# A change to a kernel

A Trainium2 kernel in Tile. Each change is traced through the code before it is run; then its result is given, and at the end why.

## The inputs

From the reference program:

~~~python
D_MODEL = 1024
BATCH = 1
SEQ = 256
DEPTH = 2
POOL_WINDOWS = (2, 4, 8, 16)
POOL_GROUPS = len(POOL_WINDOWS)
POOL_GROUP_DIM = D_MODEL // POOL_GROUPS
POOL_WIDTH = POOL_GROUPS * POOL_GROUP_DIM
ATTN_GROUPS = ((128, 1), (512, 4), (2048, 16))
HEADS_PER_GROUP = 4
N_HEADS = HEADS_PER_GROUP * len(ATTN_GROUPS)
HEAD_DIM = D_MODEL // 8
ATTN_WIDTH = N_HEADS * HEAD_DIM
ATTN_OUT = HEADS_PER_GROUP * HEAD_DIM
Q_BLOCK = 64
NEG_INF = -1e30
N_BUCKETS = 32
MAX_DISTANCE = 1024
D_FF = ((8 * D_MODEL // 3 + 255) // 256) * 256
CONV_WIDTH = 3
EPS = 1e-6
SPLITS = [int(s) for s in np.cumsum([POOL_WIDTH, ATTN_WIDTH, ATTN_WIDTH, ATTN_WIDTH, D_MODEL])]
IN_WIDTH = POOL_WIDTH + 3 * ATTN_WIDTH + 2 * D_MODEL
N_EVEN = (DEPTH + 1) // 2
N_ODD = DEPTH // 2
HGRN_DIM = D_MODEL // 2
HGRN_HEAD_DIM = 128
HGRN_HEADS = HGRN_DIM // HGRN_HEAD_DIM
HGRN_CHUNK = 64
S5_DIM = D_MODEL - HGRN_DIM
S5_GROUP = 16
S5_GROUPS = S5_DIM // S5_GROUP
S5_STATE = 64
S5_DT_MIN = 1e-3
def setup_inputs(seed=0):
    out = dict(first_inputs(seed))
    for name, value in second_inputs(seed + 1).items():
        if name != "x":
            out[name + "_2"] = value
    return out
def setup_inputs(seed=0):
    import zlib
    import numpy as np
    out = dict(_drawn_inputs(seed))
    spreads = {}
    factors = {'pool_scale': 2.943,
     'conv_b': 5.437,
     'norm_mix_g_2': 2.71,
     'norm_ffn_g_2': 2.87,
     'final_norm_g_2': 8.29,
     'hgrn_norm_g_2': 6.321,
     's5_a_re_2': 64.0,
     's5_a_im_2': 32.088,
     's5_log_dt_2': 31.768,
     's5_b_re_2': 43.904,
     's5_b_im_2': 45.08,
     's5_c_re_2': 44.056,
     's5_c_im_2': 44.656,
     's5_b_glu_2': 8.0,
     'mla_q_norm_g_2': 8.0,
     'mla_kv_norm_g_2': 8.0,
     'ffn_conv_b_2': 4.167}
    for name, (base, spread) in spreads.items():
        noise = np.random.default_rng([zlib.crc32(name.encode()), seed]).standard_normal(out[name].shape)
        drawn = base * np.exp(spread * noise) if base else spread * noise
        out[name] = __import__('jax').numpy.asarray(drawn.astype(out[name].dtype))
    for name, factor in factors.items():
        out[name] = (out[name] * factor).astype(out[name].dtype)
    return out
~~~

## The kernel

This version passes the check below. Parts that the changes do not touch are left out, as marked.

~~~python
import math
from contextlib import ExitStack
import numpy as np
import concourse.bass as bass
import concourse.tile as tile
from concourse import mybir
from concourse.masks import make_identity
F32 = mybir.dt.float32
F32R = mybir.dt.float32r
I32 = mybir.dt.int32
AF = mybir.ActivationFunctionType
ALU = mybir.AluOpType
# ... lines 13 to 15 left out
S = 256
D = 1024
FF = 2816
NF = FF // 128
# ... lines 20 to 48 left out
def _t5_buckets(rel):
    n = -rel
    half = 16
# ... lines 52 to 82 left out
def build(tc, A, O, stop=None):
# ... lines 84 to 86 left out
    with es:
        cp = pool(name="cp", bufs=1)
        wp = pool(name="wp", bufs=3)
        ap_ = pool(name="ap", bufs=2)
# ... lines 91 to 94 left out
        sp = stage.enter_context(tc.tile_pool(name="m1", bufs=2))
# ... lines 96 to 102 left out
        ident = cp.tile([128, 128], F32, name="ident")
# ... lines 104 to 113 left out
        nc.scalar.dma_start(out=edge, in_=A["edge"])
        nc.scalar.dma_start(out=cmask, in_=A["cmask"])
        nc.scalar.dma_start(out=freq, in_=A["freq"])
# ... lines 117 to 130 stand in the diff
            nc.tensor.matmul(out, lhsT=a[1], rhs=b[0], start=False, stop=stop)
        def bank(tag="mm"):
            return pp.tile([128, 512], F32, tag=tag, name="ps_" + tag, bufs={"mm": 4, "aux": 3, "sm": 1}[tag])
        def pair(t):
# ... lines 135 to 149 stand in the diff
        class Norm:
            def __init__(self, gain):
                self.g = gain
                self.X = split_pair("x")
                self.acc = ap_.tile([128, 2, S], F32, tag="acc", name="acc", bufs=1)
            def feed(self, k0, n):
                for k in range(k0, k0 + n):
                    nc.scalar.activation(self.X[0][:, k, :], h[:, k, :], AF.Copy, scale=self.g[:, k:k + 1])
                    nc.vector.scalar_tensor_tensor(
                        out=self.X[1][:, k, :], in0=h[:, k, :], scalar=self.g[:, k:k + 1],
                        in1=self.X[0][:, k, :].bitcast(F32), op0=ALU.mult, op1=ALU.subtract)
                self.squares(h, self.acc, k0, n)
# ... lines 162 to 171 left out
            def finish(self, perm=False):
                self.rs = rms_cols(self.acc, D, perm)
                self.rb = spread(self.rs)
        def sums(acc, nh, perm=False):
# ... lines 176 to 182 left out
        def rms_cols(acc, dim, perm=False, nh=2):
# ... lines 184 to 187 left out
            rs = ap_.tile([128, 4], F32, tag="rs", name="rs")
            nc.gpsimd.tensor_tensor(rs[:, :n], ms[:, :n], nhalf[:, :n], op=ALU.pow)
            return rs
        def spread(rs):
# ... lines 192 to 196 left out
            rb = ap_.tile([128, S], F32, tag="rb", name="rb")
# ... lines 198 to 215 left out
        for j in range(4):
            tr = ap_.tile([128, 768], F32, tag="hl", name="tr", bufs=4)
            for dst, row, off, st, n in ((0, j, 1, 2, 256), (256, 4 + j, 511, 1, 128),
                                         (384, 8 + j, 766, 1, 128), (512, j, 0, 2, 256)):
                src = bass.AP(tensor=sc0.tensor, offset=sc0.offset + row * 1024 + off, ap=[[st, 128], [1, n]])
                nc.gpsimd.dma_start(out=tr[:, dst:dst + n], in_=src)
            for a in (0, 384):
# ... lines 223 to 231 stand in the diff
            nc.vector.tensor_tensor(up[:, :, 8:264], ps, bc2(rb), op=ALU.mult)
            cur = up
            for lev, (a, b) in enumerate(((-1, 0), (-1, 1), (-2, 2), (-4, 4))[:gi + 1]):
                mg = (0, 1, 3, 7)[gi] if lev == 0 else ((0, 0, 2, 6)[gi] if lev == 1 else ((0, 0, 0, 4)[gi] if lev == 2 else 0))
                nx = sp.tile([128, 2, 272], F32, tag="pw", name="pw")
                lo, hi = 8 - mg, 264 + mg
                nc.gpsimd.tensor_tensor(nx[:, :, lo:hi], cur[:, :, lo + a:hi + a], cur[:, :, lo + b:hi + b], op=ALU.add)
                cur = nx
            e0 = sum(v - 1 for v in WIN[:gi])
            nl, nr = w // 2, w // 2 - 1
            eb = lambda a, n: edge[:, a:a + n].unsqueeze(1).to_broadcast([128, 2, n])
            nc.gpsimd.tensor_tensor(cur[:, :, 8:8 + nl], cur[:, :, 8:8 + nl], eb(e0, nl), op=ALU.mult)
            if nr:
# ... lines 245 to 252 stand in the diff
        def pool_proj(l, gi, P, po):
            ps = chunkA(A["w_pool"][l, gi], P, nk=2)
            for m in range(2):
                k = 2 * gi + m
                sc = V("pscale_%d" % l, k)
                nc.scalar.activation(po[0][:, k, :], ps[:, m, :], AF.Copy, scale=sc)
                nc.vector.scalar_tensor_tensor(out=po[1][:, k, :], in0=ps[:, m, :], scalar=sc,
                                               in1=po[0][:, k, :].bitcast(F32), op0=ALU.mult, op1=ALU.subtract)
# ... lines 261 to 272 stand in the diff
        par = [lambda t, i=i: t.rearrange("p (k c) -> p c k", c=2)[:, i, :] for i in range(2)]
        ckv = lambda t: t.rearrange("p (c k) -> p c k", c=2)
        kcv = lambda t: t.rearrange("p (k c) -> p c k", c=2)
        def v_group(l, g, X, rs, qkv):
            pss = chunkB([A["w_v"][l, g, c] for c in range(2)], X, nat if g == 0 else par)
            for t in range(2):
                r = rs[:, t:t + 1] if g == 0 else rs[:, 2 + t:3 + t]
# ... lines 280 to 301 left out
        def attention(l, j, qkv, ao):
            base = (j % 2) * 1536
            po = bank("aux")
            for t in range(2):
                T = lambda i: qkv[:, base + i * 256 + t * 128:base + i * 256 + t * 128 + 128]
# ... lines 307 to 325 left out
            nc.scalar.copy(kcv(ao[0][:, j, :]), ckv(po[:, :256]))
            nc.vector.tensor_tensor(kcv(ao[1][:, j, :]), ckv(po[:, :256]), kcv(ao[0][:, j, :].bitcast(F32)),
                                    op=ALU.subtract)
        def gates(l, m, X, rb):
            ps = chunkA(A["w_gate"][l, m], X)
            g = ap_.tile([128, 2, S], F32, tag="gate", name="gate", bufs=3)
            nc.vector.tensor_tensor(g, ps, bc2(rb), op=ALU.mult)
# ... lines 333 to 370 stand in the diff
            v_group(l, 2, X, rs, qkv)
            qk_head(l, 0, X, rb, qkv)
            for j in range(1, 4):
                qk_head(l, j, X, rb, qkv)
                attention(l, j - 1, qkv, ao)
            g = {0: gates(l, 0, X, rb), 1: gates(l, 1, X, rb)}
            attention(l, 3, qkv, ao)
            mg = split_pair("mg")
            for m in range(8):
                merge(l, m, g.pop(m), po, ao, mg)
                if m + 2 < 8:
                    g[m + 2] = gates(l, m + 2, X, rb)
# ... lines 383 to 395 stand in the diff
                a = ag[:, 0, :]
                w = [cw(j)[:, i:i + 1] for j in range(3)]
                j0 = shifts.index(0)
                nc.scalar.activation(c, a, AF.Identity, scale=w[j0], bias=cb[:, i:i + 1])
                for j, sh in enumerate(shifts):
                    if sh < 0:
                        o, s_ = slice(-sh, S), slice(0, S + sh)
                    elif sh > 0:
                        o, s_ = slice(0, S - sh), slice(sh, S)
                    else:
                        continue
                    nc.vector.scalar_tensor_tensor(out=c[:, o], in0=a[:, s_], scalar=w[j], in1=c[:, o],
                                                   op0=ALU.mult, op1=ALU.add)
                nc.scalar.activation(c, c, act)
# ... lines 410 to 424 stand in the diff
            def __init__(self, gf, gm):
                g = ap_.tile([128, 8], F32, tag="gg", name="gg", bufs=1)
# ... lines 427 to 433 stand in the diff
                    t = ap_.tile([128, S], F32, tag="cv", name="hg", bufs=2)
                    nc.gpsimd.tensor_scalar(t, h[:, k, :], self.gf[:, k:k + 1], None, op0=ALU.mult)
                    a = self.acc2[:, k % 2, :]
                    if k < 2:
                        nc.gpsimd.tensor_tensor(a, t, t, op=ALU.mult)
                    else:
                        nc.gpsimd.tensor_tensor(t, t, t, op=ALU.mult)
                        nc.gpsimd.tensor_tensor(a, a, t, op=ALU.add)
            def finish(self):
                r1 = rms_cols(self.acc, D)
                ps = sums(self.acc2, 2)
                r2 = ap_.tile([128, 4], F32, tag="ms", name="r2")
                nc.vector.tensor_tensor(r2[:, 0:2], r1[:, 0:2], r1[:, 0:2], op=ALU.mult)
                nc.vector.tensor_tensor(r2[:, 0:2], r2[:, 0:2], ps[:, 0:2], op=ALU.mult)
                nc.vector.tensor_scalar(r2[:, 0:2], r2[:, 0:2], 1.0 / D, EPS, op0=ALU.mult, op1=ALU.add)
                nc.gpsimd.tensor_tensor(r2[:, 2:4], r2[:, 0:2], nhalf[:, 0:2], op=ALU.pow)
                self.rs = ap_.tile([128, 4], F32, tag="rs", name="rs")
                nc.vector.tensor_tensor(self.rs[:, 0:2], r1[:, 0:2], r2[:, 2:4], op=ALU.mult)
                self.rb = spread(self.rs)
                rb1 = spread(r1)
                for k in range(8):
                    nc.vector.scalar_tensor_tensor(out=h[:, k, :], in0=h[:, k, :], scalar=self.gf[:, k:k + 1],
                                                   in1=rb1, op0=ALU.mult, op1=ALU.mult)
# ... lines 457 to 462 left out
        def cos_sin(cos, sin, th):
            nc.scalar.activation(sin, th, AF.Sin)
            nc.scalar.activation(cos, th, AF.Sin, scale=0.5)
            nc.vector.tensor_tensor(cos, cos, cos, op=ALU.mult)
            nc.vector.tensor_scalar(cos, cos, -2.0, 1.0, op0=ALU.mult, op1=ALU.add)
        class S5:
            def __init__(self):
# ... lines 470 to 479 stand in the diff
                nc.gpsimd.memset(two, 2.0)
                nc.vector.tensor_scalar(ld, ld, 1.0 / math.log(2.0), -160.0, op0=ALU.mult, op1=ALU.max)
                G2(dt, two, ld, op=ALU.pow)
                V2(t0, ar, dt, op=ALU.mult)
                nc.vector.tensor_scalar(t0, t0, 1.0 / math.log(2.0), -160.0, op0=ALU.mult, op1=ALU.max)
                G2(rho, two, t0, op=ALU.pow)
# ... lines 486 to 491 left out
                cs = P[:, 21:37, :].rearrange("p (c k) s -> p c k s", c=2)
# ... lines 493 to 502 left out
                V2(cr, xr, ar, op=ALU.mult)
                V2(t0, xi, ai, op=ALU.mult)
                V2(cr, cr, t0, op=ALU.add)
                V2(cr, cr, den, op=ALU.mult)
                V2(ci, xi, ar, op=ALU.mult)
# ... lines 508 to 567 stand in the diff
            d, lo, half, hg = [t[:, i, :] for i in range(4)]
            nc.vector.tensor_tensor(d, V("lb_0"), V("lb_1"), op=ALU.subtract)
            nc.scalar.activation(d, d, AF.Tanh, scale=0.5)
            nc.vector.tensor_scalar(half, d, -0.25, 0.25, op0=ALU.mult, op1=ALU.add)
            nc.vector.tensor_scalar(lo, d, 0.25, 0.75, op0=ALU.mult, op1=ALU.add)
            nc.vector.tensor_scalar(hg, V("hg"), 0.5, None, op0=ALU.mult)
            return lo, half, hg
        def split(dst, k, src, scale=None, eng=None):
            if scale is None:
                nc.scalar.copy(dst[0][:, k, :], src)
                (eng or nc.gpsimd).tensor_tensor(dst[1][:, k, :], src, dst[0][:, k, :].bitcast(F32), op=ALU.subtract)
            else:
                nc.scalar.activation(dst[0][:, k, :], src, AF.Copy, scale=scale)
# ... lines 581 to 588 stand in the diff
            q, F, P, gs, u = [w1[:, 4 * i:4 * i + 4, :] for i in range(5)]
            o_ = F
            flat = lambda t: t.rearrange("p a b -> p (a b)")
# ... lines 592 to 616 stand in the diff
                nc.scalar.activation(u[:, ut, :], t, AF.Gelu_apprx_tanh)
                split(z, ut, u[:, ut, :])
            def head_in(hd):
                ps = chunkA(A["w_eqf"][hd], X)
                nc.vector.tensor_tensor(q[:, hd, :], ps[:, 0, :], rb, op=ALU.mult)
# ... lines 622 to 627 left out
                for c in range(4):
                    cs = slice(c * 64, c * 64 + 64)
# ... lines 630 to 637 left out
            def head_core(hd):
# ... lines 639 to 641 left out
                st = stt[:, (hd % 2) * 384:(hd % 2) * 384 + 384]
# ... lines 643 to 655 left out
                pd = bank("aux")
# ... lines 657 to 664 left out
                po = bank("aux")
# ... lines 666 to 695 left out
            head_core(3)
            gate(1)
            for i in range(4):
# ... lines 699 to 712 stand in the diff
        def rope_tables():
            pos = ap_.tile([128, S], I32, tag="cv", name="pos", bufs=2)
            nc.scalar.dma_start(out=pos, in_=A["pos"])
            th = ap_.tile([128, 2, S], F32, tag="gate", name="th", bufs=3)
# ... lines 717 to 720 left out
        def rotate(dst, x):
            t = ap_.tile([128, 2, S], F32, tag="gate", name="rt", bufs=3)
            nc.gpsimd.tensor_tensor(t, x, bc2(cs2[:, 1]), op=ALU.mult)
            nc.vector.tensor_tensor(dst, x, bc2(cs2[:, 0]), op=ALU.mult)
# ... lines 725 to 732 stand in the diff
            qr = [w1[:, 16:18, :], w1[:, 18:20, :]]
            kr = w1[:, 20:22, :]
            kraw = w1[:, 22:24, :]
            vv = w2[:, 0:8, :].rearrange("p a b -> p (a b)")
            cq, ckv_ = w2[:, 8:11, :], w2[:, 11:13, :]
            qraw = [w2[:, 14:16, :], w2[:, 16:18, :]]
# ... lines 739 to 741 left out
            dsts = [w2[:, 8:10, :], w2[:, 10:12, :]]
            accq = ap_.tile([128, 2, S], F32, tag="acc", name="accq", bufs=1)
            def low_rank(x, gname, n, dst, dim):
                for k in range(n):
                    split(dst, k, x[:, k, :], scale=V(gname, k))
                a = accq[:, 0, :] if n == 3 else accq[:, 1, :]
                sq = ap_.tile([128, 2, S], F32, tag="sq", name="sq", bufs=1)
                nc.gpsimd.tensor_tensor(a, x[:, 0, :], x[:, 0, :], op=ALU.mult)
                for k in range(1, n):
                    nc.gpsimd.tensor_tensor(sq[:, 0, :], x[:, k, :], x[:, k, :], op=ALU.mult)
# ... lines 752 to 770 stand in the diff
                ps = chunkA(A["w_uq"][c], cq2, nk=3)
                if c < 2:
                    nc.vector.tensor_tensor(qraw[c], ps, bc2(rqb), op=ALU.mult)
                    rotate(qr[c], qraw[c])
                else:
                    nc.vector.tensor_tensor(qn[:, 2 * c - 4:2 * c - 2, :], ps, bc2(rqb), op=ALU.mult)
            qchunk(0)
            qchunk(1)
            for c in range(2):
                pss = chunkB([A["w_uv"][c]], ckv2, nat, nk=2)
                for t in range(2):
                    nc.scalar.activation(vv[:, t * 1024 + c * 512:t * 1024 + c * 512 + 512], pss[t], AF.Copy,
                                         scale=rk[:, t:t + 1])
# ... lines 784 to 787 left out
            def head(hd):
# ... lines 789 to 793 left out
                for t in range(2):
# ... lines 795 to 797 left out
                    for b in range(2):
                        nc.tensor.matmul(ps[:, o:o + n], lhsT=g[r, b, qs], rhs=kr[r, b, 0:n], start=False, stop=b == 1,
                                         tile_position=(32 * i, 0))
# ... lines 801 to 808 left out
                po = bank("aux")
# ... lines 810 to 819 left out
            nn = Norm(V("ffn2_1"))
            project_residual(lambda i: A["w_oo"][i], ao, nn, 1.0)
            return nn
        nm = Norm(V("norm1_0"))
        for i in range(4):
            nm.feed(2 * i, 2)
        for l in range(2):
            nm = mixer(l, nm)
# ... lines 828 to 830 left out
            if l == 0:
                nn = Norm(V("norm1_1"))
            else:
                stage.close()
                sp = stage.enter_context(tc.tile_pool(name="e2", bufs=2))
                s5 = S5()
                lbp = hgrn_params()
# ... lines 838 to 844 stand in the diff
                return
        for l in range(2):
            nm = even_layer(nm, s5, lbp) if l == 0 else odd_layer(nm)
# ... lines 848 to 850 left out
            if l == 0:
                stage.close()
                sp = stage.enter_context(tc.tile_pool(name="o2", bufs=2))
# ... lines 854 to 857 left out
            nn = Norm(V("mix2_1") if l == 0 else V("final2"))
# ... lines 859 to 861 left out
            nm = nn
# ... lines 863 to 865 left out
        nm.finish()
        for i in range(8):
            nc.vector.scalar_tensor_tensor(out=h[:, i, :], in0=h[:, i, :], scalar=V("final2", i), in1=nm.rb,
# ... lines 869 to 877 stand in the diff
    fm = lambda v: v.reshape(-1, 128).T
    vec = np.zeros((128, NVEC), np.float32)
# ... lines 880 to 905 left out
    win = f("w_in")
    q0, k0, v0, gp0, ga0 = 1024, 2560, 4096, 5632, 6656
# ... lines 908 to 910 left out
    up_cols = np.concatenate([np.concatenate([t128(i), FF + t128(i)]) for i in range(NF)])
    both = lambda fn: np.stack([fn(0), fn(1)])
    A["w_u"] = both(lambda l: _tiles(win[l, :, :1024]))
    A["w_qk"] = both(lambda l: _tiles(win[l][:, qk_cols]).reshape(4, 3, 128, 2048))
    tokw = lambda w, nk, n: (w.reshape(w.shape[0] // (128 * nk), nk, 128, w.shape[1] // n, n)
                             .transpose(3, 0, 2, 1, 4).reshape(w.shape[1] // n, w.shape[0] // (128 * nk), 128, nk * n))
# ... lines 917 to 926 stand in the diff
    A["w_eqf"] = _tiles(ew[:, qf_cols])
    A["w_ei"] = tokw(ew[:, 1024:1536], 4, 512)[0]
    A["w_eg"] = _tiles(ew[:, 1536:2048])
    A["w_eu"] = _tiles(ew[:, 2048:2560])
    A["w_glu"] = _tiles(f("s5_w_glu_2")[0])
    A["w_eo"] = _tiles(f("even_w_out_2")[0])
    st = lambda v: v.reshape(16, 128).T
    A["s5_a"] = np.stack([st(f("s5_a_re_2")[0]), st(f("s5_a_im_2")[0]),
                          st(np.repeat(f("s5_log_dt_2")[0][:, None], 64, axis=1))], axis=1)
    def blocks(v):
# ... lines 937 to 940 left out
        return o.reshape(128, 16, 32)
    A["s5_b"] = np.stack([blocks(f("s5_b_re_2")[0]), blocks(f("s5_b_im_2")[0])], axis=1)
    A["s5_c"] = np.stack([blocks(f("s5_c_re_2")[0].transpose(0, 2, 1)),
                          blocks(f("s5_c_im_2")[0].transpose(0, 2, 1))], axis=1)
# ... lines 945 to 951 stand in the diff
    nope = (heads + np.arange(128)[None]).reshape(-1)
    A["w_uq"] = _tiles(f("mla_w_uq_2")[0][:, np.concatenate([x1[0], x2[0], x1[1], x2[1], nope])])
    kvh = np.arange(8)[:, None] * 256
    kcol = (kvh + np.arange(128)[None]).reshape(-1)
    A["w_uk"] = _tiles(f("mla_w_ukv_2")[0][:, kcol])
# ... lines 957 to 968 left out
    A = {k: nc.dram_tensor(k, v.shape, mybir.dt.from_np(v.dtype), kind="ExternalInput").ap() for k, v in arrays.items()}
# ... lines 970 to 975 left out
~~~

## The check

Each version is built for the chip and then run in the instruction-level simulator with its race detector on. The run must end, and the outputs must be finite and agree with the reference within bounds. A version can fail by a data race, a semaphore race, a deadlock, NaN or inf, wrong values, a read of memory that it has not written, or a refusal by the build. The simulator fills memory that was never written with NaN and refuses most reads of bytes that still belong to an earlier tile. Tile gives a tile its slot at its first write; tiles of one tag take their slots in the order in which the code first writes them, while other ready work may be reordered; a deadlock over slots is found when the kernel is built.

## Change 1, to the kernel above

~~~diff
--- before.py
+++ after.py
@@ -117,14 +117,27 @@
         make_identity(nc, ident)
         nc.gpsimd.memset(ones, 1.0)
         nc.gpsimd.memset(nhalf, -0.5)
-        def wload(src, n):
+        class Piece:
+            def __init__(self, raw, c0, n, eng=None):
+                self.c0 = c0
+                self.hi = wp.tile([128, 1024], F32R, tag="whi", name="whi", bufs=4)
+                nc.scalar.copy(self.hi[:, :n], raw[:, c0:c0 + n])
+                self.lo = wp.tile([128, 1024], F32R, tag="wlo", name="wlo", bufs=4)
+                (eng or nc.vector).tensor_tensor(self.lo[:, :n], raw[:, c0:c0 + n], self.hi[:, :n].bitcast(F32),
+                                                 op=ALU.subtract)
+            def at(self, c, n=128):
+                c -= self.c0
+                return self.hi[:, c:c + n], self.lo[:, c:c + n]
+        def fetch(src, n):
             raw = wp.tile([128, 2048], F32, tag="raw", name="raw", bufs=2)
             nc.sync.dma_start(out=raw[:, :n], in_=src)
-            hi = wp.tile([128, 2048], F32R, tag="whi", name="whi", bufs=3)
-            nc.scalar.copy(hi[:, :n], raw[:, :n])
-            lo = wp.tile([128, 2048], F32R, tag="wlo", name="wlo", bufs=3)
-            nc.vector.tensor_tensor(lo[:, :n], raw[:, :n], hi[:, :n].bitcast(F32), op=ALU.subtract)
-            return hi, lo
+            return raw
+        class Chunk:
+            def __init__(self, src, n, eng=None):
+                raw = fetch(src, n)
+                self.p = [Piece(raw, c, min(1024, n - c), eng) for c in range(0, n, 1024)]
+            def at(self, c, n=128):
+                return self.p[c // 1024].at(c, n)
         def mm3(out, a, b, start, stop):
             nc.tensor.matmul(out, lhsT=a[0], rhs=b[0], start=start, stop=False)
             nc.tensor.matmul(out, lhsT=a[0], rhs=b[1], start=False, stop=False)
@@ -135,15 +148,35 @@
             return t.rearrange("p (a b) -> p a b", a=2)
         def bc2(t):
             return t.unsqueeze(1).to_broadcast([128, 2, S])
-        def chunkA(src, X, nk=8, width=256):
-            hi, lo = wload(src, nk * 256)
+        def chunkA(src, X, nk=8):
+            w = Chunk(src, nk * 256)
             ps = bank()
             for m in range(2):
                 for k in range(nk):
-                    s = slice(k * 256 + m * 128, k * 256 + m * 128 + 128)
-                    mm3(ps[:, m * 256:m * 256 + 256], (hi[:, s], lo[:, s]), (X[0][:, k, :], X[1][:, k, :]),
+                    mm3(ps[:, m * 256:m * 256 + 256], w.at((m * nk + k) * 128), (X[0][:, k, :], X[1][:, k, :]),
                         k == 0, k == nk - 1)
             return pair(ps)
+        def chunksA(srcs, X, nk=8, late=2):
+            pss = [bank() for _ in srcs]
+            n = nk * 128
+            P = {}
+            raws = []
+            for c, src in enumerate(srcs):
+                raws.append(fetch(src, 2 * n))
+                P[c, 0] = Piece(raws[c], 0, n)
+                if c == 1:
+                    P[0, 1] = Piece(raws[0], n, n)
+            def part(c, m, k0, k1, p):
+                for k in range(k0, k1):
+                    mm3(pss[c][:, m * 256:m * 256 + 256], p.at((m * nk + k) * 128), (X[0][:, k, :], X[1][:, k, :]),
+                        k == 0, k == nk - 1)
+            for c in range(len(srcs)):
+                part(c, 0, 0, nk - late, P[c, 0])
+            for c in range(len(srcs)):
+                part(c, 0, nk - late, nk, P[c, 0])
+            for c in range(len(srcs)):
+                part(c, 1, 0, nk, P.get((c, 1)) or Piece(raws[c], n, n))
+            return [pair(p) for p in pss]
         def split_pair(name, nk=8, dst=None):
             return (ap_.tile([128, nk, S], F32R, tag="hl", name=name + "h", bufs=4),
                     ap_.tile([128, nk, S], F32R, tag="hl", name=name + "l", bufs=4))
@@ -223,9 +256,8 @@
                 ps = bank("aux")
                 nc.tensor.matmul(ps[:, :384], lhsT=flip, rhs=tr[:, a:a + 384], start=True, stop=True)
                 nc.vector.tensor_copy(tabs[:, j, a:a + 384], ps[:, :384])
-        def pool_group(l, gi, X, rb):
+        def pool_group(l, gi, ps, rb):
             w = WIN[gi]
-            ps = chunkA(A["w_u"][l, gi], X)
             up = sp.tile([128, 2, 272], F32, tag="up", name="up")
             nc.gpsimd.memset(up[:, :, 0:8], 0.0)
             nc.gpsimd.memset(up[:, :, 264:272], 0.0)
@@ -245,8 +277,8 @@
                 nc.gpsimd.tensor_tensor(cur[:, :, 264 - nr:264], cur[:, :, 264 - nr:264], eb(e0 + nl, nr), op=ALU.mult)
             nc.vector.scalar_tensor_tensor(out=cur[:, :, 8:264], in0=cur[:, :, 8:264], scalar=1.0 / w,
                                            in1=up[:, :, 8:264], op0=ALU.mult, op1=ALU.subtract)
-            ph = sp.tile([128, 2, S], F32R, tag="plh", name="plh")
-            pl = sp.tile([128, 2, S], F32R, tag="pll", name="pll")
+            ph = sp.tile([128, 2, S], F32R, tag="plh", name="plh", bufs=3)
+            pl = sp.tile([128, 2, S], F32R, tag="pll", name="pll", bufs=3)
             nc.scalar.copy(ph, cur[:, :, 8:264])
             nc.gpsimd.tensor_tensor(pl, cur[:, :, 8:264], ph.bitcast(F32), op=ALU.subtract)
             return ph, pl
@@ -261,12 +293,11 @@
         def chunkB(srcs, X, toks, nk=4, n=512):
             pss = [bank() for _ in toks]
             for c, src in enumerate(srcs):
-                hi, lo = wload(src, nk * n)
-                for t, tok in enumerate(toks):
-                    for k in range(nk):
-                        kk = c * nk + k
-                        mm3(pss[t][:, :n], (tok(X[0][:, kk, :]), tok(X[1][:, kk, :])),
-                            (hi[:, k * n:k * n + n], lo[:, k * n:k * n + n]),
+                w = Chunk(src, nk * n)
+                for k in range(nk):
+                    kk = c * nk + k
+                    for t, tok in enumerate(toks):
+                        mm3(pss[t][:, :n], (tok(X[0][:, kk, :]), tok(X[1][:, kk, :])), w.at(k * n, n),
                             kk == 0, kk == nk * len(srcs) - 1)
             return pss
         nat = [lambda t, i=i: t[:, i * 128:i * 128 + 128] for i in range(2)]
@@ -333,38 +364,40 @@
             nc.scalar.activation(g, g, AF.Tanh, scale=0.5)
             return g
         def merge(l, m, g, po, ao, mg):
-            hi, lo = wload(A["w_ab"][l, m], 1536)
+            w = Chunk(A["w_ab"][l, m], 1536)
             ps = bank()
             for half, src, k0, nk in ((0, po, 0, 8), (1, ao, 8, 4)):
                 for k in range(nk):
-                    s = slice((k0 + k) * 128, (k0 + k) * 128 + 128)
-                    mm3(ps[:, half * 256:half * 256 + 256], (hi[:, s], lo[:, s]), (src[0][:, k, :], src[1][:, k, :]),
+                    mm3(ps[:, half * 256:half * 256 + 256], w.at((k0 + k) * 128), (src[0][:, k, :], src[1][:, k, :]),
                         k == 0, k == nk - 1)
             nc.vector.scalar_tensor_tensor(out=g, in0=g, scalar=1.0, in1=pair(ps), op0=ALU.add, op1=ALU.mult)
             nc.gpsimd.tensor_tensor(g[:, 0, :], g[:, 0, :], g[:, 1, :], op=ALU.add)
             nc.scalar.copy(mg[0][:, m, :], g[:, 0, :])
             nc.gpsimd.tensor_tensor(mg[1][:, m, :], g[:, 0, :], mg[0][:, m, :].bitcast(F32), op=ALU.subtract)
         def project_residual(chunk, X, nm, scale):
+            pss = chunksA([chunk(i) for i in range(3)], X, late=1)
             for i in range(4):
-                ps = chunkA(chunk(i), X)
+                ps = pss[i] if i < 3 else chunkA(chunk(i), X)
                 hs = h[:, 2 * i:2 * i + 2, :]
                 nc.vector.scalar_tensor_tensor(out=hs, in0=ps, scalar=scale, in1=hs, op0=ALU.mult, op1=ALU.add)
                 nm.feed(2 * i, 2)
         def mixer(l, nm):
-            nm.finish(perm=True)
-            X, rb, rs = nm.X, nm.rb, nm.rs
+            X = nm.X
             qkv = ap_.tile([128, 6144], F32, tag="b24", name="qkv")
             br = ap_.tile([128, 2, 12, S], F32R, tag="b24", name="br")
             po = (br[:, 0, :8], br[:, 1, :8])
             ao = (br[:, 0, 8:], br[:, 1, 8:])
             P = {}
-            P[0] = pool_group(l, 0, X, rb)
-            P[1] = pool_group(l, 1, X, rb)
+            pss = chunksA([A["w_u"][l, i] for i in range(3)], X)
+            nm.finish(perm=True)
+            rb, rs = nm.rb, nm.rs
+            for i in range(3):
+                P[i] = pool_group(l, i, pss[i], rb)
+            ps3 = chunkA(A["w_u"][l, 3], X)
             pool_proj(l, 0, P[0], po)
-            P[2] = pool_group(l, 2, X, rb)
-            pool_proj(l, 1, P[1], po)
-            P[3] = pool_group(l, 3, X, rb)
-            pool_proj(l, 2, P[2], po)
+            P[3] = pool_group(l, 3, ps3, rb)
+            for i in range(1, 3):
+                pool_proj(l, i, P[i], po)
             v_group(l, 0, X, rs, qkv)
             pool_proj(l, 3, P[3], po)
             v_group(l, 1, X, rs, qkv)
@@ -383,13 +416,15 @@
             nn = Norm(V("norm2_%d" % l))
             project_residual(lambda i: A["w_o"][l, i], mg, nn, 0.5)
             return nn
-        def ffn(nm, win, cw, cb, wdown, act, shifts, feed):
+        def ffn(nm, win, cw, cb, wdown, act, shifts, feed, side=None):
+            X = nm.X
+            pss = chunksA([win(i) for i in range(3)], X)
             nm.finish()
-            X, rb = nm.X, nm.rb
+            rb = nm.rb
             ah = ap_.tile([128, NF, S], F32R, tag="b24", name="ah")
             al = ap_.tile([128, NF, S], F32R, tag="b24", name="al")
             for i in range(NF):
-                ps = chunkA(win(i), X)
+                ps = pss[i] if i < 3 else chunkA(win(i), X)
                 ag = ap_.tile([128, 2, S], F32, tag="gate", name="ag", bufs=3)
                 nc.vector.tensor_tensor(ag, ps, bc2(rb), op=ALU.mult)
                 c = ap_.tile([128, S], F32, tag="cv", name="cv", bufs=2)
@@ -410,15 +445,24 @@
                 nc.gpsimd.tensor_tensor(c, c, ag[:, 1, :], op=ALU.mult)
                 nc.scalar.copy(ah[:, i, :], c)
                 nc.gpsimd.tensor_tensor(al[:, i, :], c, ah[:, i, :].bitcast(F32), op=ALU.subtract)
+                for _ in range(2):
+                    next(side or iter(()), None)
             hk = NF // 2
+            pd = {}
+            def down(m, c):
+                w = Chunk(wdown(m, c), hk * 128)
+                if c == 0:
+                    pd[m] = bank()
+                for k in range(hk):
+                    kk = c * hk + k
+                    mm3(pd[m][:, :S], w.at(k * 128), (ah[:, kk, :], al[:, kk, :]), kk == 0, kk == NF - 1)
+            for m in range(3):
+                down(m, 0)
             for m in range(8):
-                ps = bank()
-                for c in range(2):
-                    hi, lo = wload(wdown(m, c), hk * 128)
-                    for k in range(hk):
-                        s = slice(k * 128, k * 128 + 128)
-                        kk = c * hk + k
-                        mm3(ps[:, :S], (hi[:, s], lo[:, s]), (ah[:, kk, :], al[:, kk, :]), kk == 0, kk == NF - 1)
+                if m > 2:
+                    down(m, 0)
+                down(m, 1)
+                ps = pd.pop(m)
                 nc.vector.tensor_tensor(h[:, m, :], ps[:, :S], h[:, m, :], op=ALU.add)
                 feed(m)
         class EdgeNorm(Norm):
@@ -427,7 +471,7 @@
                 nc.vector.tensor_tensor(g, gf, gm, op=ALU.mult)
                 Norm.__init__(self, g)
                 self.gf = gf
-                self.acc2 = sp.tile([128, 2, S], F32, tag="t3", name="acc2")
+                self.acc2 = sp.tile([128, 2, S], F32, tag="acc2", name="acc2", bufs=1)
             def feed(self, k0, n):
                 Norm.feed(self, k0, n)
                 for k in range(k0, k0 + n):
@@ -470,10 +514,11 @@
                 P = sp.tile([128, 37, 16], F32, name="s5p", bufs=1)
                 self.P = P
                 nc.scalar.dma_start(out=P[:, 0:3, :], in_=A["s5_a"])
-                self.C = sp.tile([128, 2, 16, 32], F32, name="s5c", bufs=1)
-                nc.scalar.dma_start(out=self.C, in_=A["s5_c"])
-                nc.gpsimd.tensor_scalar(self.C[:, 1], self.C[:, 1], -1.0, None, op0=ALU.mult)
-                Bm = sp.tile([128, 2, 16, 32], F32, tag="E", name="s5b", bufs=1)
+                self.C = sp.tile([128, 3, 16, 32], F32, name="s5c", bufs=1)
+                nc.scalar.dma_start(out=self.C[:, 0:2], in_=A["s5_c"])
+                nc.gpsimd.tensor_scalar(self.C[:, 2], self.C[:, 1], -1.0, None, op0=ALU.mult)
+                self.E = sp.tile([128, 2, 16, S], F32, name="E", bufs=1)
+                Bm = self.E[:, :, :, S - 32:]
                 nc.scalar.dma_start(out=Bm, in_=A["s5_b"])
                 ar, ai, ld, dt, rho, t0, t1, xr, xi, den, cr, ci, two = [P[:, i, :] for i in range(13)]
                 V2, G2 = nc.vector.tensor_tensor, nc.gpsimd.tensor_tensor
@@ -508,60 +553,67 @@
                 V2(t1, xr, ai, op=ALU.mult)
                 V2(ci, ci, t1, op=ALU.subtract)
                 V2(ci, ci, den, op=ALU.mult)
-                bb = sp.tile([128, 2, 16, 32], F32, tag="zz", name="bb", bufs=1)
-                tm = sp.tile([128, 16, 32], F32, tag="t1", name="tm")
+                bb = [sp.tile([128, 16, 32], F32, tag="t%d" % c, name="bb", bufs=1) for c in range(2)]
+                tm = self.E[:, 0, :, S - 96:S - 64]
                 x = lambda c: c.unsqueeze(2).to_broadcast([128, 16, 32])
-                G2(bb[:, 0], Bm[:, 0], x(cr), op=ALU.mult)
+                G2(bb[0], Bm[:, 0], x(cr), op=ALU.mult)
                 G2(tm, Bm[:, 1], x(ci), op=ALU.mult)
-                G2(bb[:, 0], bb[:, 0], tm, op=ALU.subtract)
-                G2(bb[:, 1], Bm[:, 1], x(cr), op=ALU.mult)
+                G2(bb[0], bb[0], tm, op=ALU.subtract)
+                G2(bb[1], Bm[:, 1], x(cr), op=ALU.mult)
                 G2(tm, Bm[:, 0], x(ci), op=ALU.mult)
-                G2(bb[:, 1], bb[:, 1], tm, op=ALU.add)
+                G2(bb[1], bb[1], tm, op=ALU.add)
                 self.B = sp.tile([128, 2, 4, 128], F32, name="s5bt", bufs=1)
                 for c in range(2):
                     ps = bank("aux")
                     for ut in range(4):
-                        nc.tensor.transpose(ps[:, ut * 128:ut * 128 + 128],
-                                            bb[:, c, 4 * ut:4 * ut + 4, :].rearrange("p a b -> p (a b)"), ident)
+                        nc.tensor.transpose(ps[:, ut * 128:ut * 128 + 128], bb[c][:, 4 * ut:4 * ut + 4, :].rearrange("p a b -> p (a b)"),
+                                            ident)
                     nc.vector.tensor_copy(self.B[:, c].rearrange("p a b -> p (a b)"), ps)
-            def turn(self, ut, E, t):
+            def turn(self):
+                E = self.E
                 nc.gpsimd.memset(E[:, 0, :, 0:1], 1.0)
                 nc.gpsimd.memset(E[:, 1, :, 0:1], 0.0)
                 for k in range(8):
                     n = 2 ** k
-                    b = lambda c: self.cs[:, c, k, 4 * ut:4 * ut + 4].unsqueeze(2).to_broadcast([128, 4, n])
+                    for s_ in range(0, 16, 4):
+                        q = slice(s_, s_ + 4)
+                        b = lambda c: self.cs[:, c, k, q].unsqueeze(2).to_broadcast([128, 4, n])
+                        t = [sp.tile([128, 4, 128], F32, tag="t%d" % c, name="t", bufs=1)[:, :, :n] for c in range(2)]
+                        for c in range(2):
+                            nc.gpsimd.tensor_tensor(E[:, c, q, n:2 * n], E[:, c, q, 0:n], b(0), op=ALU.mult)
+                            nc.gpsimd.tensor_tensor(t[c], E[:, c, q, 0:n], b(1), op=ALU.mult)
+                        nc.gpsimd.tensor_tensor(E[:, 0, q, n:2 * n], E[:, 0, q, n:2 * n], t[1], op=ALU.add)
+                        nc.gpsimd.tensor_tensor(E[:, 1, q, n:2 * n], E[:, 1, q, n:2 * n], t[0], op=ALU.subtract)
+                        yield
+            def run(self, ut, u, room):
+                py = bank("aux")
+                for i0 in (0, 2):
+                    pw = [bank("aux"), bank("aux")]
                     for c in range(2):
-                        nc.gpsimd.tensor_tensor(E[:, c, :, n:2 * n], E[:, c, :, 0:n], b(0), op=ALU.mult)
-                        nc.gpsimd.tensor_tensor(t[:, c, :, :n], E[:, c, :, 0:n], b(1), op=ALU.mult)
-                    nc.gpsimd.tensor_tensor(E[:, 0, :, n:2 * n], E[:, 0, :, n:2 * n], t[:, 1, :, :n], op=ALU.subtract)
-                    nc.gpsimd.tensor_tensor(E[:, 1, :, n:2 * n], E[:, 1, :, n:2 * n], t[:, 0, :, :n], op=ALU.add)
-                return E
-            def run(self, ut, E, u):
-                py = bank("aux")
-                for i in range(4):
-                    st = 4 * ut + i
-                    r = slice(32 * i, 32 * i + 32)
-                    pw = bank("aux")
-                    for c in range(2):
-                        nc.tensor.matmul(pw[:, c * S:c * S + S], lhsT=self.B[r, c, ut, :], rhs=u[r, :],
-                                         start=True, stop=True, tile_position=(32 * i, 0))
-                    e = lambda c: bc2(E[:, c, i, :])
-                    t1 = sp.tile([128, 2, S], F32, tag="t1", name="t1")
-                    t2 = sp.tile([128, 2, S], F32, tag="t3", name="t3")
-                    nc.vector.tensor_tensor(t1, pair(pw), e(0), op=ALU.mult)
-                    nc.vector.tensor_tensor(t2, pair(pw), e(1), op=ALU.mult)
-                    nc.gpsimd.tensor_tensor(t1[:, 0], t1[:, 0], t2[:, 1], op=ALU.add)
-                    nc.gpsimd.tensor_tensor(t1[:, 1], t1[:, 1], t2[:, 0], op=ALU.subtract)
-                    rho = self.rho[:, st:st + 1].to_broadcast([128, S])
-                    for c in range(2):
-                        nc.vector.tensor_tensor_scan(t1[:, c], rho, t1[:, c], initial=0.0, op0=ALU.mult, op1=ALU.add)
-                    nc.vector.tensor_tensor(t2, t1, e(1), op=ALU.mult)
-                    nc.gpsimd.tensor_tensor(t1, t1, e(0), op=ALU.mult)
-                    nc.gpsimd.tensor_tensor(t1[:, 0], t1[:, 0], t2[:, 1], op=ALU.subtract)
-                    nc.vector.tensor_tensor(t1[:, 1], t1[:, 1], t2[:, 0], op=ALU.add)
-                    for c in range(2):
-                        nc.tensor.matmul(py[r, :S], lhsT=self.C[:, c, st, :], rhs=t1[:, c],
-                                         start=c == 0, stop=c == 1, tile_position=(0, 32 * i))
+                        for i in (i0, i0 + 1):
+                            r = slice(32 * i, 32 * i + 32)
+                            nc.tensor.matmul(pw[i - i0][:, c * S:c * S + S], lhsT=self.B[r, c, ut, :], rhs=u[r, :],
+                                             start=True, stop=True, tile_position=(32 * i, 0))
+                    T = []
+                    for i in (i0, i0 + 1):
+                        st = 4 * ut + i
+                        e = lambda c: bc2(self.E[:, c, st, :])
+                        t1, t2 = room(st)
+                        T.append((t1, t2))
+                        nc.vector.tensor_tensor(t1, pair(pw[i - i0]), e(0), op=ALU.mult)
+                        nc.vector.tensor_tensor(t2, pair(pw[i - i0]), e(1), op=ALU.mult)
+                        nc.gpsimd.tensor_tensor(t1[:, 0], t1[:, 0], t2[:, 1], op=ALU.subtract)
+                        nc.gpsimd.tensor_tensor(t1[:, 1], t1[:, 1], t2[:, 0], op=ALU.add)
+                        rho = self.rho[:, st:st + 1].to_broadcast([128, S])
+                        for c in range(2):
+                            nc.vector.tensor_tensor_scan(t1[:, c], rho, t1[:, c], initial=0.0, op0=ALU.mult, op1=ALU.add)
+                        nc.vector.tensor_tensor(t2, t1, e(1), op=ALU.mult)
+                        nc.gpsimd.tensor_tensor(t1, t1, e(0), op=ALU.mult)
+                    for n, (c, which, half) in enumerate(((0, 1, 1), (1, 1, 0), (0, 0, 0), (2, 0, 1))):
+                        for i in (i0, i0 + 1):
+                            nc.tensor.matmul(py[32 * i:32 * i + 32, :S], lhsT=self.C[:, c, 4 * ut + i, :],
+                                             rhs=T[i - i0][which][:, half], start=n == 0, stop=n == 3,
+                                             tile_position=(0, 32 * i))
                 return py
         def hgrn_params():
             t = sp.tile([128, 4, 4], F32, name="lbp", bufs=1)
@@ -581,8 +633,7 @@
                 nc.vector.scalar_tensor_tensor(out=dst[1][:, k, :], in0=src, scalar=scale,
                                                in1=dst[0][:, k, :].bitcast(F32), op0=ALU.mult, op1=ALU.subtract)
         def even_layer(nm, s5, lbp):
-            nm.finish()
-            X, rb, rs = nm.X, nm.rb, nm.rs
+            X = nm.X
             lo, half, hg = lbp
             w1 = ap_.tile([128, 24, S], F32, tag="b24", name="w1")
             w2 = ap_.tile([128, 24, S], F32, tag="b24", name="w2")
@@ -592,25 +643,21 @@
             iv = flat(w1[:, 20:24, :])
             K, kst = w2[:, 0:2, :], w2[:, 2:4, :]
             kT, att, stt = flat(w2[:, 4:7, :]), flat(w2[:, 7:9, :]), flat(w2[:, 9:12, :])
-            Eb = [w2[:, 12:20, :].rearrange("p (c a) b -> p c a b", c=2),
-                  sp.tile([128, 2, 4, S], F32, tag="E", name="E", bufs=1)]
-            tmp = flat(w2[:, 20:24, :]).rearrange("p (c a b) -> p c a b", c=2, a=4)
+            rooms = [[w2[:, 12 + 4 * i + 2 * c:14 + 4 * i + 2 * c, :] for c in range(2)] for i in range(3)]
+            room = lambda st: rooms[st % 3]
             nc.gpsimd.memset(w2[:, 4:9, :], 0.0)
-            for i in range(2):
-                s5.turn(i, Eb[i], tmp)
+            pss = chunksA([A["w_eu"][c] for c in range(2)], X)
+            nm.finish()
+            rb, rs = nm.rb, nm.rs
             for c in range(2):
-                ps = chunkA(A["w_eu"][c], X)
-                nc.vector.tensor_tensor(u[:, 2 * c:2 * c + 2, :], ps, bc2(rb), op=ALU.mult)
+                nc.vector.tensor_tensor(u[:, 2 * c:2 * c + 2, :], pss[c], bc2(rb), op=ALU.mult)
             pss = chunkB([A["w_ei"][c] for c in range(2)], X, nat)
             for t in range(2):
                 nc.scalar.activation(iv[:, t * 512:t * 512 + 512], pss[t], AF.Copy, scale=rs[:, t:t + 1])
-            zz = sp.tile([128, 2, 4, S], F32R, tag="zz", name="zz", bufs=1)
-            z = (zz[:, 0], zz[:, 1])
             yc = split_pair("yc")
+            z = (yc[0][:, 4:8], yc[1][:, 4:8])
             def s5_tile(ut):
-                py = s5.run(ut, Eb[ut % 2], u[:, ut, :])
-                if ut + 2 < 4:
-                    s5.turn(ut + 2, Eb[ut % 2], tmp)
+                py = s5.run(ut, u[:, ut, :], room)
                 t = ap_.tile([128, S], F32, tag="cv", name="y5", bufs=2)
                 nc.vector.scalar_tensor_tensor(out=t, in0=u[:, ut, :], scalar=V("s5d", ut), in1=py[:, :S],
                                                op0=ALU.mult, op1=ALU.add)
@@ -699,14 +746,12 @@
                 head_out(i)
             bg = sp.tile([128, 4], F32, name="bg", bufs=1)
             nc.vector.tensor_scalar(bg, V("bglu"), 0.5, None, op0=ALU.mult)
-            for c in range(2):
-                ps = chunkA(A["w_glu"][c], z, nk=4)
-                for m in range(2):
-                    k = 2 * c + m
-                    t = ap_.tile([128, S], F32, tag="cv", name="gl", bufs=2)
-                    nc.scalar.activation(t, ps[:, m, :], AF.Tanh, scale=0.5, bias=bg[:, k:k + 1])
-                    nc.vector.scalar_tensor_tensor(out=t, in0=t, scalar=1.0, in1=u[:, k, :], op0=ALU.add, op1=ALU.mult)
-                    split(yc, 4 + k, t, scale=0.5)
+            pss = [chunkA(A["w_glu"][c], z, nk=4) for c in range(2)]
+            for k in range(4):
+                t = ap_.tile([128, S], F32, tag="cv", name="gl", bufs=2)
+                nc.scalar.activation(t, pss[k // 2][:, k % 2, :], AF.Tanh, scale=0.5, bias=bg[:, k:k + 1])
+                nc.vector.scalar_tensor_tensor(out=t, in0=t, scalar=1.0, in1=u[:, k, :], op0=ALU.add, op1=ALU.mult)
+                split(yc, 4 + k, t, scale=0.5)
             nn = Norm(V("ffn2_0"))
             project_residual(lambda i: A["w_eo"][i], yc, nn, 1.0)
             return nn
@@ -725,8 +770,7 @@
             nc.gpsimd.tensor_tensor(dst[:, 0], dst[:, 0], t[:, 1], op=ALU.subtract)
             nc.gpsimd.tensor_tensor(dst[:, 1], dst[:, 1], t[:, 0], op=ALU.add)
         def odd_layer(nm):
-            nm.finish()
-            X, rb, rs = nm.X, nm.rb, nm.rs
+            X = nm.X
             w1 = ap_.tile([128, 24, S], F32, tag="b24", name="w1")
             w2 = ap_.tile([128, 24, S], F32, tag="b24", name="w2")
             qn, kn = w1[:, 0:8, :], w1[:, 8:16, :]
@@ -752,19 +796,20 @@
                     nc.gpsimd.tensor_tensor(a, a, sq[:, 0, :], op=ALU.add)
                 r = rms_cols(a.unsqueeze(1), dim, nh=1)
                 return r, spread(r)
+            pss = chunksA([A["w_oin"][c] for c in range(3)], X)
+            nm.finish()
+            rb, rs = nm.rb, nm.rs
             for c in range(2):
-                ps = chunkA(A["w_oin"][c], X)
-                nc.vector.tensor_tensor(dsts[c], ps, bc2(rb), op=ALU.mult)
+                nc.vector.tensor_tensor(dsts[c], pss[c], bc2(rb), op=ALU.mult)
             rq, rqb = low_rank(cq, "qg", 3, cq2, 384)
-            ps = chunkA(A["w_oin"][2], X)
+            ps = pss[2]
             nc.vector.tensor_tensor(ckv_[:, 1, :], ps[:, 0, :], rb, op=ALU.mult)
             nc.vector.tensor_tensor(kraw[:, 0, :], ps[:, 1, :], rb, op=ALU.mult)
             rk, rkb = low_rank(ckv_, "kvg", 2, ckv2, 256)
-            hi, lo = wload(A["w_or"], 1024)
+            w = Chunk(A["w_or"], 1024)
             ps = bank()
             for k in range(8):
-                s = slice(k * 128, k * 128 + 128)
-                mm3(ps[:, :S], (hi[:, s], lo[:, s]), (X[0][:, k, :], X[1][:, k, :]), k == 0, k == 7)
+                mm3(ps[:, :S], w.at(k * 128), (X[0][:, k, :], X[1][:, k, :]), k == 0, k == 7)
             nc.vector.tensor_tensor(kraw[:, 1, :], ps[:, :S], rb, op=ALU.mult)
             rotate(kr, kraw)
             def qchunk(c):
@@ -838,7 +883,7 @@
                 nn = EdgeNorm(V("normf"), V("mix2_0"))
             ffn(nm, lambda i: A["w_up"][l, i], lambda j: V("cw_%d_%d" % (l, j)), V("cb_%d" % l),
                 lambda m, c: A["w_down"][l, m, c], AF.Gelu_apprx_tanh, (-1, 0, 1),
-                lambda m: nn.feed(m, 1))
+                lambda m: nn.feed(m, 1), side=s5.turn() if l else None)
             nm = nn
             tap("hf%d" % l, h)
             if stop == "f%d" % l:
@@ -869,9 +914,9 @@
                                            op0=ALU.mult, op1=ALU.mult)
             if i % 2:
                 nc.sync.dma_start(out=O["out"][:, i - 1:i + 1, :], in_=h[:, i - 1:i + 1, :])
-def _tiles(w, widths=256):
+def _tiles(w, n=2):
     K, M = w.shape
-    return w.reshape(K // 128, 128, M // widths, widths).transpose(2, 1, 0, 3).reshape(M // widths, 128, -1)
+    return w.reshape(K // 128, 128, M // (128 * n), n, 128).transpose(2, 1, 3, 0, 4).reshape(M // (128 * n), 128, -1)
 def prepare(inp):
     f = lambda n: np.asarray(inp[n])
     A = dict(_shape_constants())
@@ -917,10 +962,10 @@
     A["w_v"] = both(lambda l: tokw(win[l][:, v0:v0 + 1536], 4, 512))
     A["w_gate"] = both(lambda l: _tiles(win[l][:, gate_cols]))
     A["w_pool"] = both(lambda l: np.concatenate([_tiles(f("w_pool")[l, g]) for g in range(4)]))
-    A["w_ab"] = both(lambda l: np.concatenate([_tiles(f("w_a")[l], 128), _tiles(f("w_b")[l], 128)], axis=2))
+    A["w_ab"] = both(lambda l: np.concatenate([_tiles(f("w_a")[l], 1), _tiles(f("w_b")[l], 1)], axis=2))
     A["w_o"] = both(lambda l: _tiles(f("w_o")[l]))
     A["w_up"] = both(lambda l: _tiles(f("w_up")[l][:, up_cols]))
-    down = lambda w: _tiles(w, 128).reshape(8, 128, 2, 11 * 128).transpose(0, 2, 1, 3)
+    down = lambda w: _tiles(w, 1).reshape(8, 128, 2, 11 * 128).transpose(0, 2, 1, 3)
     A["w_down"] = both(lambda l: down(f("w_down")[l]))
     ew = f("even_w_in_2")[0]
     qf_cols = np.concatenate([np.concatenate([t128(i), 512 + t128(i)]) for i in range(4)])
@@ -945,7 +990,7 @@
     ow = f("odd_w_in_2")[0]
     rep = lambda c: np.tile(c, 4)
     A["w_oin"] = _tiles(ow[:, np.concatenate([np.arange(640), rep(640 + np.arange(32))])])
-    A["w_or"] = _tiles(ow[:, rep(672 + np.arange(32))], 128)[0]
+    A["w_or"] = _tiles(ow[:, rep(672 + np.arange(32))], 1)[0]
     heads = np.arange(8)[:, None] * 192
     x1 = (heads + 128 + np.arange(32)[None]).reshape(2, 128)
     x2 = (heads + 160 + np.arange(32)[None]).reshape(2, 128)
~~~

### Trace

1. Hunks in order.
- `wload` becomes `Piece`/`fetch`/`Chunk`: tags `raw` (2 × 8 KiB), `whi`/`wlo` (4 × 4 KiB each, were 3 × 8).
- `chunkA` reindexed; new `chunksA` holds up to three `mm` banks.
- `pool_group` takes `ps`; `plh`/`pll` go to 3 slots.
- `chunkB` swaps its t and k loops.
- `merge`, `project_residual`, `mixer`, `ffn`: `finish` moves after the first matmuls; `down` runs ahead; `side` generator added.
- `EdgeNorm.acc2` gets its own tag.
- `S5`: `E` covers all 16 states, `Bm`/`tm` lie inside it, C has a third plane, tags `t0`/`t1`; `turn`, `run` rewritten.
- `even_layer`: `rooms` in `w2`, `z` inside `yc`, glu reordered. `odd_layer`: `chunksA`, `Chunk`.
- `_tiles` layout (m, k, 128).

2. Layout. `transpose(2, 1, 3, 0, 4)` gives [chunk, p, m, k, 128], so the block for (m, k) is at `(m*nk+k)*128`. That is what `chunkA` reads: m=0, k=0 → 0; m=1, k=0, nk=8 → 1024; m=1, k=7 → 1920. With n=1 the block is at k*128, as `merge`, `down` and `w_or` read it. `w_ab` concatenates 8 and 4 blocks: (8+3)*128 = 1408 < 1536.

3. Could an `at` straddle two pieces? `self.p[c // 1024]`: steps are 128 or 512, both divide 1024. `down` has n = 1408, pieces 1024 and 384; k=7 → 896 in piece 0, k=8 → 1024 in piece 1 at offset 0, k=10 → 256..384. `chunkB` k=3 → 1536..2048. No straddle. For nk=3, n=768, one piece.

4. `chunksA` slots, three sources, nk=8. First writes: P00 (raw0), P10 (raw1), P01 (raw0), P20 (raw2). Raw2 needs raw0's slot; raw0's last reader is P01, written at c=1 before raw2 is fetched in the code. Does P20 then starve? It is the fourth of four `whi` slots. The fifth, P11, needs P00's slot; P00's last reader is `part(0, 0, nk - late, nk, ...)`, ahead in PE code order, and needing only X. The sixth, P21, takes P10's, also done by then. `P.get((c, 1)) or Piece(...)`: a `Piece` has no length, so it is true. Two sources also create P01 at c==1. No cycle.

5. PSUM `mm`, four banks. In `mixer` pss hold three, `ps3` the fourth; the next, in `pool_proj(l, 0, ...)`, needs pss[0], released by `pool_group` 0's multiply, which stands earlier. `ps3` is read by `pool_group(l, 3, ...)` after `pool_proj(0)`; other slots are free then. `plh`: P[0..2] fill three slots, P[3] takes P[0]'s after `pool_proj(l, 0, ...)`, which precedes it. In `ffn`, pss plus i=3 make four. `down`: pd[0..2], then m=0 finishes and frees, m=3 takes the fourth; m=7 finds its bank. `project_residual` likewise.

6. Accumulation in `down`: group m has `kk == 0` in c=0 and continues in c=1 in its own bank, with other groups in other banks between. The Trainium skill's PSUM page says `first_mm` clears only the output's bank over the written quadrants, so open groups in different banks do not disturb each other. `chunkB` interleaves two banks the same way.

7. `finish` after the matmuls: X holds `h * g` without the norm factor, and the factor enters through `bc2(rb)` afterwards; no matmul in `chunksA` reads rb. `EdgeNorm.finish` rewrites h, which `chunksA` does not read. In `odd_layer`, `accq` shares tag `acc` with one slot, and its `tile()` call now precedes `finish`; the slot goes at first write, inside `low_rank`, after `finish` in the code. The rb of the norm is still used after `low_rank` of `ckv_`; that use (`kraw[:, 1, :]`) does not depend on `rkb`, so a wait there ends.

8. `E` writes and reads. `Bm` is columns 224..255 and `tm` 160..191 of plane 0; disjoint. DMA writes `Bm`, Pool reads it into `bb`; `tm` is written before each read. `turn` writes column 0, then n..2n: k=0 → 1, k=3 → 8..15, k=7 → 128..255, the first to touch `Bm`, and these later writes are dependences within one tile. Is all of E written? 8 × 4 = 32 yields; `ffn` calls `next` 2 × 22 = 44 times with l=1, so the body of the last block runs at call 32. Every column is set before `even_layer`. For l=0 `s5` is not evaluated.

9. Tags `t0`, `t1`, one slot each: `bb` (512 floats) and t (4 × 128 floats) match in size. `bb` lives until the transposes; t of a block is read by the two closing Pool operations before the next block's t is written. No wait on something later.

10. Signs. `E[:, 0] = E0*cos + E1*sin`, `E[:, 1] = E1*cos - E0*sin`: the conjugate of the former E. Input turn: formerly wr·Er + wi·Ei; now `t1[:, 0] - t2[:, 1]` with Ei negated: equal; the imaginary half likewise. Output formerly C0(sr·Er − si·Ei) − C1(si·Er + sr·Ei). With Ei' = −Ei: C0·sr·Er + C0·si·Ei' − C1·si·Er + C1·sr·Ei'. The tuple list is (0,1,1) = C0·t2[1], (1,1,0) = C1·t2[0], (0,0,0) = C0·t1[0], (2,0,1) = −C1·t1[1]. All four match, and plane 2 is written from plane 1 by Pool, with plane 1 no longer negated.

11. `run` banks. Three `aux`: `py` is first written after the first pw pair, so order is pw0, pw1, py, pw2, pw3. pw2 takes pw0's slot once its Vector reads end, while py stays. No deadlock. Do two row tiles share a bank? i0 writes `pw[0]`, i0+1 writes `pw[1]`; separate, and the Trainium skill's PSUM page says that different row tiles are not able to access the same bank at the same time. `py` has quadrants i0 and i0+1 open together: the same page says groups in different quadrants of one bank are independent, and column tiles may share a bank. `start=n == 0` fires once per quadrant.

12. Rooms: `rooms[2][1]` is `w2[:, 22:24, :]`; rooms occupy rows 12..23, while kT, att, stt end at 12. Room st%3 is fully written by the two Vector multiplies before any read; at st=3 room 0 is rewritten after st=0's matmuls read T. Both planes are F32 like `self.C`.

13. `z` inside `yc[4:8]`: `split(yc, 4 + k, ...)` overwrites z. Both glu chunks are issued before the first such split, so the split waits for z's readers; with the old loop it would have corrupted chunk 1. Two `mm` banks suffice. The `hl` tag holds X and yc, four slots; the new Norm pair needs X's, whose readers are earlier.

14. Space in e2, KiB per partition: before E 8, zz 8, t1 4, t3 4, C 4 = 28; now E 32, C 6, t0+t1 4, acc2 2 = 44: +16,384 bytes. Weights: 64 → 48 KiB, −16,384 bytes. Net zero over printed tags. In m1, +4 KiB against −16.

15. Weighing. The forms of `qk_head` and other left-out callers, and most of `head_core`, are unseen; the visible `chunkA` signature still serves calls without `width`. No fault follows from the printed lines. The riskiest new access is the `split(yc, 4 + k, ...)` over z, closed by `pss = [chunkA(A["w_glu"][c], z, nk=4) for c in range(2)]` coming first; next is E's aliasing, closed by the 44 calls against 32 yields. The forecast is a pass.

Verdict before the run: it passes the check (chance of passing: 83 in 100).

### Result

The version passed the check.

## Why change 1 passed

A near version deadlocked:

~~~text
DeadlockException: Deadlock detected!
Tile up_410 (needed by I-411, InstMemset from kernel.py::256) is waiting for a slot of tag 'up' (without tag= or offset=, a tile's tag is its name) of pool 'm1' (bufs=2); all of that tag's slots are held by up_383, up_395.
Tile raw_189 (needed by I-190, InstDMACopy from kernel.py::133) is waiting for a slot of tag 'raw' (without tag= or offset=, a tile's tag is its name) of pool 'wp' (bufs=2); all of that tag's slots are held by raw_185, raw_187.
If the tiles on a line above must be live at the same time, raise bufs= for their tag or give some of them another tag.
  line 1008, in kernel: with tile.TileContext(nc) as tc:
~~~

From that version to this one:

~~~diff
--- before.py
+++ after.py
@@ -158,7 +158,13 @@
             return pair(ps)
         def chunksA(srcs, X, nk=8, late=2):
-            raws = [fetch(s_, nk * 256) for s_ in srcs]
             pss = [bank() for _ in srcs]
-            first = [Piece(r, 0, nk * 128) for r in raws]
+            n = nk * 128
+            P = {}
+            raws = []
+            for c, src in enumerate(srcs):
+                raws.append(fetch(src, 2 * n))
+                P[c, 0] = Piece(raws[c], 0, n)
+                if c == 1:
+                    P[0, 1] = Piece(raws[0], n, n)
             def part(c, m, k0, k1, p):
                 for k in range(k0, k1):
@@ -166,9 +172,9 @@
                         k == 0, k == nk - 1)
             for c in range(len(srcs)):
-                part(c, 0, 0, nk - late, first[c])
+                part(c, 0, 0, nk - late, P[c, 0])
             for c in range(len(srcs)):
-                part(c, 0, nk - late, nk, first[c])
+                part(c, 0, nk - late, nk, P[c, 0])
             for c in range(len(srcs)):
-                part(c, 1, 0, nk, Piece(raws[c], nk * 128, nk * 128))
+                part(c, 1, 0, nk, P.get((c, 1)) or Piece(raws[c], n, n))
             return [pair(p) for p in pss]
         def split_pair(name, nk=8, dst=None):
@@ -388,6 +394,8 @@
             for i in range(3):
                 P[i] = pool_group(l, i, pss[i], rb)
-            P[3] = pool_group(l, 3, chunkA(A["w_u"][l, 3], X), rb)
-            for i in range(3):
+            ps3 = chunkA(A["w_u"][l, 3], X)
+            pool_proj(l, 0, P[0], po)
+            P[3] = pool_group(l, 3, ps3, rb)
+            for i in range(1, 3):
                 pool_proj(l, i, P[i], po)
             v_group(l, 0, X, rs, qkv)
~~~

The easiest place to break is the third `fetch` inside `chunksA`. Tag `raw` has `bufs=2`, and each raw tile is read twice: by the `Piece` for its first half and by the one for its second. `raws[2]` therefore cannot take a slot until both halves of `raws[0]` are read.

The line that keeps this right is `P[0, 1] = Piece(raws[0], n, n)` under `if c == 1`, ahead of the third fetch. Tiles `whi` and `wlo` are then first written in the order P00, P10, P01, P20, which fills four slots, and `raws[0]` is free before P20 needs `raws[2]`.

The near version fetched all three, made all of `first`, and only later wrote `Piece(raws[c], nk * 128, nk * 128)`. By the order rule of one tag, the second half of `raws[0]` came after `first[2]`; `first[2]` needed `raws[2]`, which needed that second half. The message shows it: `raw_189` waits, slots held by `raw_185` and `raw_187`. The `up_410` line is likely a consequence: its holders serve earlier `pool_group` calls, fed by the stalled `chunksA`; `up` keeps two slots in the passing version.

The deciding rule comes from the check's statement on first writes, and the message agrees.

On a chip. No chip run of this version is shown, and a pass in the simulator leaves that open.

The trace in hindsight. The forecast was right. Step 4 decided it: it listed the writes P00, P10, P01, P20 and named P01 as the last reader of `raws[0]`, "written at c=1 before raw2 is fetched in the code". That is exactly what the near version lacked.

Step 15 left the callers and the bodies of `qk_head` and `head_core` open as unprinted; the pass settles them in the simulator. It also settles the space doubt of step 14, which covered printed tags only.

To carry over. When a loader splits one raw tile into pieces made at different times, list the first writes of every tag in code order and check that the last piece of the oldest raw tile precedes the first piece that needs its slot.
